# Engine order used to break ties in the kernel's own list scheduler (`Order.run`)

A Trainium2 kernel in Tile, reviewed for correctness before it was run.

## The reference

~~~python
import math
import jax
import jax.numpy as jnp
from jax import lax
import numpy as np
D_MODEL = 1024
BATCH = 1
SEQ = 2048
DEPTH = 1
DEC_BATCH = 8
DEC_SEQ = 16
PAST_LEN = 1024
CHUNK = 64
SGU_CHUNK = 128
Q_BLOCK = 128
MIX_WIDTH = D_MODEL
WIDTH_A = MIX_WIDTH // 2
WIDTH_B = MIX_WIDTH // 2
N_HEADS_A = 4
HEAD_DIM_A = WIDTH_A // N_HEADS_A
N_HEADS_B = 4
HEAD_DIM_V = WIDTH_B // N_HEADS_B
HEAD_DIM_QK = HEAD_DIM_V // 2
QK_WIDTH = N_HEADS_B * 2 * HEAD_DIM_QK
IN_WIDTH = 3 * WIDTH_A + 2 * QK_WIDTH + 2 * WIDTH_B
SPLIT_POINTS = (WIDTH_A, 2 * WIDTH_A, 3 * WIDTH_A,
                3 * WIDTH_A + QK_WIDTH, 3 * WIDTH_A + 2 * QK_WIDTH,
                3 * WIDTH_A + 2 * QK_WIDTH + WIDTH_B)
NORM_EPS = 1e-6
NEG_INF = -1e30
kernel_name = "hybrid_gmlp_diffattn_stream_step"
def rms_norm(x, g):
    xf = x.astype(jnp.float32)
    y = xf * lax.rsqrt(jnp.mean(xf * xf, axis=-1, keepdims=True) + NORM_EPS)
    return (y * g.astype(jnp.float32)).astype(x.dtype)
def alibi_slopes():
    h = jnp.arange(1, N_HEADS_B + 1, dtype=jnp.float32)
    return jnp.exp2(-8.0 * h / N_HEADS_B)
def spatial_gate(v, g, w_s, b_s):
    bsz, t = v.shape[0], v.shape[1]
    length = min(t, SGU_CHUNK)
    n_chunks = t // length
    vn = rms_norm(v, g).reshape(bsz, n_chunks, length, N_HEADS_A, HEAD_DIM_A)
    causal = jnp.tril(jnp.ones((length, length), dtype=w_s.dtype))
    w = w_s[:, :length, :length] * causal
    bias = jnp.transpose(b_s[:, :length])[:, :, None]
    out = jnp.einsum("hts,bnshd->bnthd", w, vn) + bias
    return out.reshape(bsz, t, N_HEADS_A, HEAD_DIM_A)
def diff_attend(q, k, v, q_pos, k_pos, lam):
    s = jnp.einsum("bqhcd,bkhcd->bchqk", q.astype(jnp.float32), k.astype(jnp.float32)) * (HEAD_DIM_QK ** -0.5)
    dist = jnp.abs(q_pos[:, None] - k_pos[None, :]).astype(jnp.float32)
    allowed = (k_pos[None, :] // CHUNK) <= (q_pos[:, None] // CHUNK)
    s = s - alibi_slopes()[None, None, :, None, None] * dist
    s = jnp.where(allowed, s, NEG_INF)
    p = jax.nn.softmax(s, axis=-1)
    a = p[:, 0] - lam * p[:, 1]
    return jnp.einsum("bhqk,bkhd->bqhd", a, v.astype(jnp.float32)).astype(v.dtype)
def mixer_layer(x, pos0, past_k, past_v, layer_idx, blocked,
                norm_g, w_in, sgu_norm_g, sgu_w, sgu_b, q_norm_g, k_norm_g,
                lambda_q1, lambda_k1, lambda_q2, lambda_k2, subln_g, w_out):
    bsz, t = x.shape[0], x.shape[1]
    h = rms_norm(x, norm_g)
    z = jnp.einsum("btd,de->bte", h, w_in)
    u_a, v_a, g_a, q, k, v, g_b = jnp.split(z, SPLIT_POINTS, axis=-1)
    y_a = u_a.reshape(bsz, t, N_HEADS_A, HEAD_DIM_A) * spatial_gate(
        v_a.reshape(bsz, t, N_HEADS_A, HEAD_DIM_A), sgu_norm_g, sgu_w, sgu_b)
    y_a = y_a.reshape(bsz, t, WIDTH_A) * jax.nn.silu(g_a)
    q = rms_norm(q.reshape(bsz, t, N_HEADS_B, 2, HEAD_DIM_QK), q_norm_g)
    k = rms_norm(k.reshape(bsz, t, N_HEADS_B, 2, HEAD_DIM_QK), k_norm_g)
    v = v.reshape(bsz, t, N_HEADS_B, HEAD_DIM_V)
    lam_init = 0.8 - 0.6 * math.exp(-0.3 * layer_idx)
    lam = (jnp.exp(jnp.sum(lambda_q1.astype(jnp.float32) * lambda_k1.astype(jnp.float32)))
           - jnp.exp(jnp.sum(lambda_q2.astype(jnp.float32) * lambda_k2.astype(jnp.float32)))
           + lam_init)
    q_pos = pos0 + jnp.arange(t, dtype=jnp.int32)
    if past_k is None:
        k_all, v_all, k_pos = k, v, q_pos
    else:
        k_all = jnp.concatenate([past_k.astype(k.dtype), k], axis=1)
        v_all = jnp.concatenate([past_v.astype(v.dtype), v], axis=1)
        k_pos = jnp.arange(k_all.shape[1], dtype=jnp.int32)
    if blocked:
        n_blocks = t // Q_BLOCK
        q_blocks = jnp.moveaxis(q.reshape(bsz, n_blocks, Q_BLOCK, N_HEADS_B, 2, HEAD_DIM_QK), 1, 0)
        pos_blocks = q_pos.reshape(n_blocks, Q_BLOCK)
        o = lax.map(lambda args: diff_attend(args[0], k_all, v_all, args[1], k_pos, lam),
                    (q_blocks, pos_blocks))
        o = jnp.moveaxis(o, 0, 1).reshape(bsz, t, N_HEADS_B, HEAD_DIM_V)
    else:
        o = diff_attend(q, k_all, v_all, q_pos, k_pos, lam)
    o = rms_norm(o, subln_g) * (1.0 - lam_init)
    y_b = o.reshape(bsz, t, WIDTH_B) * jax.nn.silu(g_b)
    y = jnp.einsum("bte,ed->btd", jnp.concatenate([y_a, y_b], axis=-1), w_out)
    return (x + y, k, v, v_a)
def setup_inputs(seed: int = 0) -> dict:
    key = jax.random.key(seed)
    ks = jax.random.split(key, 18)
    f32 = jnp.float32
    def nrm(k, shape, scale):
        return scale * jax.random.normal(k, shape, f32)
    return {
        "x_prompt": nrm(ks[0], (BATCH, SEQ, D_MODEL), 1.0),
        "x_sample": nrm(ks[1], (DEC_BATCH, DEC_SEQ, D_MODEL), 1.0),
        "cache_k": nrm(ks[2], (DEPTH, DEC_BATCH, PAST_LEN, N_HEADS_B, 2, HEAD_DIM_QK), 1.0),
        "cache_v": nrm(ks[3], (DEPTH, DEC_BATCH, PAST_LEN, N_HEADS_B, HEAD_DIM_V), 1.0),
        "norm_g": 1.0 + nrm(ks[4], (DEPTH, D_MODEL), 0.05),
        "w_in": nrm(ks[5], (DEPTH, D_MODEL, IN_WIDTH), D_MODEL ** -0.5),
        "sgu_norm_g": 1.0 + nrm(ks[6], (DEPTH, N_HEADS_A, HEAD_DIM_A), 0.05),
        "sgu_w": nrm(ks[7], (DEPTH, N_HEADS_A, SGU_CHUNK, SGU_CHUNK), 0.5 * SGU_CHUNK ** -0.5),
        "sgu_b": 1.0 + nrm(ks[8], (DEPTH, N_HEADS_A, SGU_CHUNK), 0.1),
        "q_norm_g": 1.0 + nrm(ks[9], (DEPTH, HEAD_DIM_QK), 0.05),
        "k_norm_g": 1.0 + nrm(ks[10], (DEPTH, HEAD_DIM_QK), 0.05),
        "lambda_q1": nrm(ks[11], (DEPTH, HEAD_DIM_QK), 0.1),
        "lambda_k1": nrm(ks[12], (DEPTH, HEAD_DIM_QK), 0.1),
        "lambda_q2": nrm(ks[13], (DEPTH, HEAD_DIM_QK), 0.1),
        "lambda_k2": nrm(ks[14], (DEPTH, HEAD_DIM_QK), 0.1),
        "subln_g": 1.0 + nrm(ks[15], (DEPTH, HEAD_DIM_V), 0.05),
        "w_out": nrm(ks[16], (DEPTH, MIX_WIDTH, D_MODEL), MIX_WIDTH ** -0.5),
    }
def reference(x_prompt, x_sample, cache_k, cache_v, norm_g, w_in, sgu_norm_g, sgu_w, sgu_b,
              q_norm_g, k_norm_g, lambda_q1, lambda_k1, lambda_q2, lambda_k2, subln_g, w_out):
    xp, xs = x_prompt, x_sample
    kp_rows, vp_rows, ks_rows, vs_rows, sgu_rows = [], [], [], [], []
    for i in range(DEPTH):
        params = (norm_g[i], w_in[i], sgu_norm_g[i], sgu_w[i], sgu_b[i], q_norm_g[i], k_norm_g[i],
                  lambda_q1[i], lambda_k1[i], lambda_q2[i], lambda_k2[i], subln_g[i], w_out[i])
        xp, kp, vp, _ = mixer_layer(xp, 0, None, None, i, True, *params)
        xs, kn, vn, va = mixer_layer(xs, PAST_LEN, cache_k[i], cache_v[i], i, False, *params)
        kp_rows.append(kp)
        vp_rows.append(vp)
        ks_rows.append(kn)
        vs_rows.append(vn)
        sgu_rows.append(va)
    new_k_prompt = jnp.stack(kp_rows)
    new_v_prompt = jnp.stack(vp_rows)
    new_k_sample = jnp.stack(ks_rows)
    new_v_sample = jnp.stack(vs_rows)
    new_sgu_v_sample = jnp.stack(sgu_rows)
    return (xp, xs, new_k_prompt, new_v_prompt, new_k_sample, new_v_sample, new_sgu_v_sample)
_drawn_inputs = setup_inputs
def setup_inputs(seed=0):
    import zlib
    import numpy as np
    out = dict(_drawn_inputs(seed))
    spreads = {}
    factors = {'sgu_norm_g': 8.0,
     'q_norm_g': 3.534,
     'lambda_k1': 3.354,
     'lambda_q2': 3.385,
     'lambda_k2': 5.055,
     'subln_g': 3.774}
    for name, (base, spread) in spreads.items():
        noise = np.random.default_rng([zlib.crc32(name.encode()), seed]).standard_normal(out[name].shape)
        drawn = base * np.exp(spread * noise) if base else spread * noise
        out[name] = jnp.asarray(drawn.astype(out[name].dtype))
    for name, factor in factors.items():
        out[name] = (out[name] * factor).astype(out[name].dtype)
    return out
~~~

## The kernel before

This version deadlocked:

~~~text
DeadlockException: Deadlock detected!
Tile sS_2661 (needed by I-2662, InstMatmult from kernel.py::356) is waiting for a slot of tag 'bank2' of pool 'psum' (bufs=1); all of that tag's slots are held by sS_2539.
If the tiles on a line above must be live at the same time, raise bufs= for their tag or give some of them another tag.
  line 1215, in kernel: with _tile.TileContext(nc, schedule_with_timeline_sim=True) as tc:
~~~

Parts that the change does not touch are left out, as marked.

~~~python
import heapq
import math
from contextlib import ExitStack
from itertools import chain
import numpy as np
import concourse.bass as bass
import concourse.tile as tile
from concourse import mybir
from concourse._compat import with_exitstack
F32 = mybir.dt.float32
F32R = mybir.dt.float32r
BF16 = mybir.dt.bfloat16
AF = mybir.ActivationFunctionType
ALU = mybir.AluOpType
AX = mybir.AxisListType
PSUM = bass.MemoryType.PSUM
DRAM = bass.MemoryType.DRAM
P = 128
D = 1024
T = 2048
NT = T // P
NB = 8
QS = 16
PAST = 1024
NK = PAST + QS
H = 4
EPS = 1e-6
SLOPES = [2.0 ** (-2.0 * (h + 1)) for h in range(H)]
LAM_INIT = 0.8 - 0.6 * math.exp(-0.3 * 0)
ISQ128 = 128.0 ** -0.5
NEG = -3.0e38
NEX = (4, 2)
NW = 10
NKB = 6
NYT = 2
XB = 3
WB = 5
RS, AS = 2.8, 100
RA, AA = 2.0, 100
RB, AB = 0.66, 12
RT, AT = 1.8, 0
LB = 1.5
OB, OT = 9, 6
V0, V1 = 0.25, 1.0
QP = 0.3
CA, CB = "dd", "ad"
def f(ap):
    return ap.bitcast(F32)
class Order:
    PE, ACT, DVE, POOL, SP = (mybir.EngineType.PE, mybir.EngineType.Activation, mybir.EngineType.DVE,
                              mybir.EngineType.Pool, mybir.EngineType.SP)
    SLACK = {PE: 180.0, SP: 300.0}
    OTHER, FETCH = 50.0, 2300.0
    class Node:
        def __init__(self, ins, idx):
            self.ins, self.idx, self.engine = ins, idx, ins.engine
            self.dma = type(ins).__name__ == "InstDMACopy"
            self.reads, self.writes = [[a for a in x if hasattr(a, "bass_ap")] for x in (ins.ins, ins.outs)]
            self.deps, self.after, self.tiles, self.new = set(), [], [], []
            self.wait = 0
    def __init__(self, tc):
        self.tc = tc
        self.nodes, self.bounds = [], []
        for i in tc.nc.cur_bb.bb.instructions:
            if type(i).__name__ == "BassTilePoolBoundary":
                self.bounds.append(i)
            else:
                self.nodes.append(self.Node(i, len(self.nodes)))
        self.masks = {}
        self.depend()
        self.buffers()
    def region(self, ap, space):
        b = ap.bass_ap
        if bass.MemoryType.PSUM in space:
            return 1
        dims = [tuple(x) for x in ap.ap]
        key = (b.tensor.name if bass.MemoryType.DRAM in space else tuple(b.tensor.shape), b.offset, tuple(dims))
        if key in self.masks:
            return self.masks[key]
        if bass.MemoryType.DRAM in space:
            unit, rows, x = 64, 1, np.array([b.offset])
        else:
            width = math.prod(b.tensor.shape[1:])
            unit, x = 1 if width <= 64 else 16, np.array([b.offset % width])
            p0, n = b.offset // width, dims[0][1]
            dims = dims[1:]
        for s, n_ in dims:
            if s:
                x = (x[:, None] + np.arange(n_)[None] * s).ravel()
        bits = np.zeros(int(x.max()) // unit + 1, np.uint8)
        bits[x // unit] = 1
        m = int.from_bytes(np.packbits(bits, bitorder="little").tobytes(), "little")
        if bass.MemoryType.DRAM not in space:
            m = sum(m << q * (width // unit + 8) for q in range(4) if p0 < 32 * q + 32 and p0 + n > 32 * q)
        self.masks[key] = m
        return m
    def depend(self):
        seen, last = {}, {}
        self.uses = {}
        for n in self.nodes:
            for ap, w in [(a, False) for a in n.reads] + [(a, True) for a in n.writes]:
                t = ap.bass_ap.tensor
                space = str(t.space)
                m, chip = self.region(ap, space), bass.MemoryType.DRAM not in space
                lo = ap.bass_ap.offset
                box = lo, lo + sum(s * (k - 1) for s, k in ap.ap) + 1, chip and ap.ap[0][1] < P
                old = seen.setdefault(t.name, [])
                for m2, j, w2, box2 in old:
                    if (w or w2) and j != n.idx and (m & m2 or ((box[2] or box2[2]) and box[0] < box2[1] and
                                                                box2[0] < box[1])):
                        n.deps.add(j)
                if w and n.engine == self.PE:
                    if t.name in last:
                        n.deps.add(last[t.name])
                    last[t.name] = n.idx
                if w:
                    old[:] = [x for x in old if x[0] & ~m or x[1] == n.idx]
                old.append((m, n.idx, w, box))
                if chip and t.name not in n.tiles:
                    n.tiles.append(t.name)
                    self.uses.setdefault(t.name, []).append(n.idx)
    def buffers(self):
        tiles = {t.name: t for t in self.tc.info.tiles}
        self.tag, self.queue, size, of_pool = {}, {}, {}, {}
        for name in sorted(self.uses, key=lambda x: self.uses[x][0]):
            if name in tiles:
                tag = str(tiles[name].cap_key)
                self.tag[name] = tag
                self.queue.setdefault(tag, []).append(name)
        for t in self.tc.info.tiles:
            if t.name in self.tag and self.tag[t.name] not in size:
                tag = self.tag[t.name]
                size[tag] = t.tag_meta.bufs, -(-t.tag_meta.max_size_bytes // P // 32) * 32
                of_pool.setdefault(tag.rsplit("_", 1)[1], []).append(tag)
        self.bufs = {k: v[0] for k, v in size.items()}
        self.under, placed, at, gone, member = {}, [], {}, [], {}
        ends = {True: 0, False: 1 << 20}
        pools = {p.name: p for p in self.tc.info.pools}
        for name, tag in self.tag.items():
            member.setdefault(tag.rsplit("_", 1)[1], set()).update(self.uses[name])
        self.gates = []
        for b in self.bounds:
            p = pools[b.bass_pool_name]
            if "SB" not in str(p.space):
                continue
            left, pid = "left" in str(p.side), str(p.id)
            if "alloc" in str(b.op):
                total = sum(size[k][0] * size[k][1] for k in of_pool.get(pid, ()))
                x = ends[left] if left else ends[left] - total
                ends[left] += total if left else -total
                at[pid] = total
                for k in of_pool.get(pid, ()):
                    for j in range(size[k][0]):
                        r = x, x + size[k][1]
                        x = r[1]
                        self.under[k, j] = [o for o, (a, c), l in placed if l == left and o[0] != k and r[0] < c and a < r[1]]
                        placed.append(((k, j), r, left))
                old = set().union(*[member.get(g, set()) for g in gone])
                if old:
                    self.gates.append([len(old), old, sorted(member.get(pid, set()) - old)])
            else:
                ends[left] -= at[pid] if left else -at[pid]
                gone.append(pid)
    def cost(self, n):
        kind = type(n.ins).__name__[4:]
        size = max([math.prod([k for s, k in a.ap[1:]]) for a in n.reads + n.writes] or [1])
        accum = len(n.writes) > 1
        if n.dma:
            return 0.0, 560.0 if n.engine == self.POOL else 400.0
        if n.engine == self.PE:
            size = math.prod([k for s, k in n.writes[0].ap[1:]])
            t = 109.0 if size <= P else 4 + 0.4455 * size
            return t + 165, t
        if n.engine == self.ACT:
            t = 165 + 0.83 * size if kind == "TensorCopy" else 205 + 0.835 * size
            return (t + 190, t + 90) if accum else (t, t - 105)
        if n.engine == self.DVE:
            t = {"TensorTensor": 160 + 1.04 * size, "TensorReduce": 160 + 1.03 * size, "Memset": 100 + 0.5 * size,
                 "Reciprocal": 162.0}.get(kind, 205 + 1.04 * size)
            if size == 1:
                return (270.0, 190.0) if kind == "TensorScalarPtr" else (165.0, 90.0)
            if kind == "TensorScalarPtr" and not n.ins.is_scalar_tensor_tensor:
                t = 170 + 0.56 * size
            return (t + 100, t - 40) if accum else (t, t - 85)
        if kind == "Memset":
            return 100 + 0.83 * size, 100 + 0.83 * size
        if "pow" in str(n.ins):
            return 300 + 200.0 * size, 250 + 200.0 * size
        t = 190 + 2.16 * size if kind == "TensorTensor" else 195 + 1.1 * size
        return t, t - 50
    def port(self, n):
        if n.dma or type(n.ins).__name__ == "InstMemset" or n.engine not in (self.DVE, self.POOL):
            return 0
        if n.engine == self.POOL:
            return 2
        wide = [a for a in n.reads if math.prod([k for s, k in a.ap[1:]]) > 8 and
                bass.MemoryType.PSUM not in str(a.bass_ap.tensor.space)]
        psum = any(bass.MemoryType.PSUM in str(a.bass_ap.tensor.space) for a in n.reads + n.writes)
        large = math.prod([k for s, k in n.writes[0].ap[1:]]) >= 512 and type(n.ins).__name__ == "InstTensorScalarPtr"
        return int(len(wide) > 1 or (len(wide) == 1 and large and not psum))
    def run(self):
        N = self.nodes
        reach = {self.PE: 54.0, self.POOL: 80.0, self.SP: 27.0}
        for n in N:
            n.wait = len(n.deps)
            for d in n.deps:
                N[d].after.append(n.idx)
        first = [[] for _ in N]
        gate = [[] for _ in N]
        def behind(a, b):
            first[a].append(b)
            N[b].wait += 1
        for q in self.queue.values():
            for a, b in zip(q, q[1:]):
                if self.uses[a][0] != self.uses[b][0]:
                    behind(self.uses[a][0], self.uses[b][0])
        for name in self.tag:
            u = self.uses[name]
            N[u[0]].new.append(name)
            for b in u[1:]:
                if u[0] not in N[b].deps:
                    behind(u[0], b)
        for g in self.gates:
            for i in g[1]:
                gate[i].append(g)
            for i in g[2]:
                N[i].wait += 1
        cost = [self.cost(n) for n in N]
        ready = [0.0] * len(N)
        left = {k: len(q) for k, q in self.queue.items()}
        users = {x: len(self.uses[x]) for x in self.tag}
        last, slot, taken, freed = {}, {}, set(), {}
        free = {n.engine: 0.0 for n in N}
        later, now_, turn, held = {e: [] for e in free}, {e: [] for e in free}, {e: [] for e in free}, set()
        port, busy = [self.port(n) for n in N], [0.0, 0.0, 0.0]
        out = {e: [] for e in free}
        dma = 0.0
        def buffer(i):
            t, pick = 0.0, []
            for name in N[i].new:
                k = self.tag[name]
                if self.queue[k][-left[k]] != name:
                    return None
                best = None
                for j in range(self.bufs[k]):
                    under = self.under.get((k, j), ())
                    if (k, j) not in taken and not any(left[u[0]] or u in taken for u in under):
                        r = max([freed.get(u, 0.0) for u in [(k, j), *under]])
                        best = min(best or (r, j), (r, j))
                if best is None:
                    return None
                t = max(t, best[0])
                pick.append((name, (k, best[1])))
            return t, pick
        def arrive(i):
            if N[i].new:
                held.add(i)
            else:
                heapq.heappush(later[N[i].engine], (ready[i], i))
        def place():
            for i in sorted(held):
                got = buffer(i)
                if got:
                    for name, s in got[1]:
                        taken.add(s)
                        slot[name] = s
                        left[s[0]] -= 1
                    ready[i] = max(ready[i], got[0])
                    held.discard(i)
                    heapq.heappush(later[N[i].engine], (ready[i], i))
                    return True
            return False
        for n in N:
            if not n.wait:
                arrive(n.idx)
        while place():
            pass
        left_over = len(N)
        while left_over:
            t, e = None, None
            for x in free:
                lock = busy[2 if x == self.DVE else 1]
                for y in ((free[x],) if now_[x] else ()) + ((max(free[x], lock),) if turn[x] else ()) + (
                        (max(free[x], later[x][0][0]),) if later[x] else ()):
                    if t is None or y < t:
                        t, e = y, x
            while later[e] and later[e][0][0] <= t:
                i = heapq.heappop(later[e])[1]
                heapq.heappush((turn if port[i] else now_)[e], i)
            lock = busy[2 if e == self.DVE else 1]
            if turn[e] and lock <= t and (not now_[e] or turn[e][0] < now_[e][0]):
                i = heapq.heappop(turn[e])
            elif now_[e]:
                i = heapq.heappop(now_[e])
            else:
                continue
            left_over -= 1
            n = N[i]
            out[e].append(i)
            if n.dma:
                size = 4 * math.prod([k for s, k in n.writes[0].ap])
                dma = max(t + self.FETCH, dma) + max(size / 280, 60.0)
                end = dma + 200
            else:
                end = t + cost[i][0]
            free[e] = t + cost[i][1]
            if port[i]:
                busy[port[i]] = free[e]
            for j in n.after:
                b = N[j].engine
                if b == e and not n.dma and not N[j].dma:
                    r = free[e]
                else:
                    r = end + reach.get(b, 35.0) + (self.SLACK.get(b, self.OTHER) if b != e or n.dma else 0)
                ready[j] = max(ready[j], r)
                N[j].wait -= 1
                if not N[j].wait:
                    arrive(j)
            more = list(first[i])
            for g in gate[i]:
                g[0] -= 1
                if not g[0]:
                    more += g[2]
            for j in more:
                ready[j] = max(ready[j], t)
                N[j].wait -= 1
                if not N[j].wait:
                    arrive(j)
            for name in n.tiles:
                if name in users:
                    last[name] = max(last.get(name, 0.0), end + 35)
                    users[name] -= 1
                    if not users[name]:
                        taken.discard(slot[name])
                        freed[slot[name]] = last[name]
            while held and place():
                pass
        info = mybir.DependencyInfo(mybir.DependencyClass.NoSync, mybir.DependencyReason.DATA)
        for q in out.values():
            for a, b in zip(q, q[1:]):
                self.tc.add_manual_dep(N[b].ins, N[a].ins.name, info, reason="order")
@with_exitstack
def trunk_step_kernel(
    ctx, tc,
    x_prompt, x_sample, cache_k, cache_v, norm_g, w_in, sgu_norm_g, sgu_w, sgu_b,
    q_norm_g, k_norm_g, lambda_q1, lambda_k1, lambda_q2, lambda_k2, subln_g, w_out,
    c_ident, c_dist, c_dist_s, c_tril, c_bd, c_slope,
    y_prompt, y_sample, new_k_p, new_v_p, new_k_s, new_v_s, new_sgu,
):
    nc = tc.nc
    act, dve, pool, sp = nc.scalar, nc.vector, nc.gpsimd, nc.sync
    class pe:
        last = None
        @staticmethod
        def matmul(*a, **k):
            pe.last = nc.tensor.matmul(*a, **k).ins
        @staticmethod
        def transpose(*a, **k):
            pe.last = nc.tensor.transpose(*a, **k).ins
    xp = x_prompt[0]
    xs = x_sample.rearrange("b t d -> (b t) d")
    nkp = new_k_p[0, 0].rearrange("t h c d -> t h (c d)")
    nvp = new_v_p[0, 0]
    nks = new_k_s[0].rearrange("b t h c d -> (b t) h (c d)")
    nvs = new_v_s[0].rearrange("b t h d -> (b t) h d")
    nsg = new_sgu[0].rearrange("b t e -> (b t) e")
    ck = cache_k[0].rearrange("b t h c d -> b t (h c d)")
    cv = cache_v[0].rearrange("b t h d -> b t (h d)")
    yp = y_prompt[0]
    ys = y_sample.rearrange("b t d -> (b t) d")
    win = w_in[0].rearrange("(k p) (s h c) -> k p s h c", p=P, s=7, h=H)
    wout = w_out[0].rearrange("(k p) e -> k p e", p=P)
    small = ctx.enter_context(tc.tile_pool(name="small", bufs=2, reuse_waits="tile"))
    const = ctx.enter_context(tc.tile_pool(name="const", bufs=1, reuse_waits="tile"))
    dram = ctx.enter_context(tc.tile_pool(name="scr", bufs=1, space=DRAM))
    def ctile(shape, name, dt=F32):
        return const.tile(shape, dt, name=name, tag=name)
    def dtile(shape, name):
        return dram.tile(shape, F32, name=name, tag=name)
    q_scr = [dtile([T + P, 2, P], f"q_scr{hp}") for hp in range(H // 2)]
    g_scr = [dtile([T + P, P], f"g_scr{h}") for h in range(H)]
    y_scr = [dtile([P, D], f"y_scr{t}") for t in range(NT + 1)]
    o_scr = dtile([P, 512], "o_scr")
    k_scr = [[dram.tile([P, 2, 512], F32R, name=f"k_scr{h}{c}", tag=f"k_scr{h}{c}") for c in range(3)]
             for h in range(H)]
    k_saved = set()
    misc = small.tile([P, 32], F32, name="misc", tag="misc", bufs=1)
    mhalf, normg, slope, neglam, lame = [misc[:, a:b] for a, b in ((0, 8), (8, 16), (16, 18), (18, 19), (19, 21))]
    bias_p, bias_s = misc[:, 21:25], misc[:, 25:29]
    dve.memset(mhalf, -0.5)
    ident = ctile([P, P], "ident")
    def constants(lams):
        sp.dma_start(slope, c_slope)
        for i, l in enumerate((lambda_q1, lambda_k1, lambda_q2, lambda_k2)):
            sp.dma_start(lams[:, i], l[0:1].partition_broadcast(P))
        for i in range(2):
            dve.tensor_tensor_reduce(out=lams[:, 4], in0=lams[:, 2 * i], in1=lams[:, 2 * i + 1], scale=1.0,
                                     scalar=0.0, op0=ALU.mult, op1=ALU.add, accum_out=lame[:, i:i + 1])
        act.activation(lame, lame, AF.Exp)
        dve.tensor_tensor(out=neglam, in0=lame[:, 1:2], in1=lame[:, 0:1], op=ALU.subtract)
        dve.tensor_scalar_add(neglam, neglam, -LAM_INIT)
    def pe_time(columns):
        return columns / 2400
    def split(src, hi, lo, lo_eng=None, scale=None):
        if scale is None:
            act.copy(hi, src)
            (lo_eng or dve).tensor_tensor(out=lo, in0=src, in1=f(hi), op=ALU.subtract)
        else:
            act.activation(hi, src, AF.Copy, scale=scale)
            dve.scalar_tensor_tensor(out=lo, in0=src, scalar=scale, in1=f(hi), op0=ALU.mult, op1=ALU.subtract)
    def rstd(out, ms):
        pool.tensor_scalar(out=ms, in0=ms, scalar1=1.0, scalar2=EPS, op0=ALU.mult, op1=ALU.add)
        pool.tensor_tensor(out=out, in0=ms, in1=mhalf[:, :out.shape[-1]], op=ALU.pow)
    def mm3(out, ah, al, bh, bl, start, stop):
        pe.matmul(out, lhsT=ah, rhs=bh, start=start, stop=False)
        pe.matmul(out, lhsT=ah, rhs=bl, start=False, stop=False)
        pe.matmul(out, lhsT=al, rhs=bh, start=False, stop=stop)
    cur = {}
    psum = ctx.enter_context(tc.tile_pool(name="psum", bufs=1, space=PSUM))
    turn = {}
    def bank(use, name):
        turn[use] = turn.get(use, -1) + 1
        b = cur[use][turn[use] % len(cur[use])]
        return psum.tile([P, 512], F32, name=name, tag=f"bank{b}")
    def plan(**uses):
        cur.clear()
        cur.update(uses)
    class Slots:
        def __init__(self, pool, **uses):
            self.pool, self.uses, self.turn = pool, uses, {}
        def tile(self, shape, dt, name, tag, bufs=1):
            if tag not in self.uses:
                return self.pool.tile(shape, dt, name=name, tag=tag, bufs=bufs)
            i = self.turn[tag] = self.turn.get(tag, -1) + 1
            return self.pool.tile(shape, dt, name=name, tag=self.uses[tag][i % len(self.uses[tag])], bufs=1)
# ... lines 436 to 439 left out
    def p1_pools(stage, at):
        cp = stage.enter_context(tc.tile_pool(name="const1", bufs=1, reuse_waits="tile"))
        sb = stage.enter_context(tc.tile_pool(name="p1", bufs=2, reuse_waits="tile"))
        sbg = stage.enter_context(tc.tile_pool(name="p1g", bufs=2, reuse_waits="tile"))
        spool = []
        def ctile1(shape, name, dt=F32):
            return cp.tile(shape, dt, name=name, tag=name)
# ... lines 447 to 460 left out
        def keep1(x, n):
            if not spool:
                spool.append(at.tile([P, D], F32, name="keep1", tag="keep1"))
            return spool[0][:, x:x + n]
        def sgu_weights():
            wsTs = at.tile([P, 2, H, P], F32R, name="wsTs", tag="wsTs")
# ... lines 467 to 474 left out
            for i, dst in enumerate((wsT, wsTs)):
                ws = sb.tile([P, H, P], F32, name="ws", tag="z")
# ... lines 477 to 489 left out
        def xload(t):
            x = (at if t < 8 or t == NT else sb).tile([P, D], F32, name="x", tag="x", bufs=2)
# ... lines 492 to 498 left out
            junk = sb.tile([P, D], BF16, name="xsq", tag="z")
            st = small.tile([P, 3], F32, name="xst", tag="xst", bufs=3)
# ... lines 501 to 508 left out
        def xpose(t, x):
            if t == NT:
                xT = [at.tile([P, 8, P], F32R, name="xTs", tag="xTs") for _ in range(2)]
            else:
                xT = (sb if t & 4 else sbg).tile([P, 2, 8, P], F32R, name="xT", tag="xT", bufs=4)
# ... lines 514 to 528 left out
        def load_w(kind, h, res):
# ... lines 530 to 532 left out
            for kc in range(8):
                w = sb.tile([P, 2, 512], F32R, name="w", tag="w", bufs=NW)
                for i in range(2):
                    raw = (sb if progress[0] else at).tile([P, 2, P], F32, name="wraw", tag="wraw", bufs=3)
# ... lines 537 to 560 left out
        def qk_group(hp, tiles, w, loads):
            for t, load in zip(tiles, loads):
                acc = yield from project(t, w, load)
                z = sb.tile([P, 512], F32, name="z", tag="z")
                act.copy(z, acc)
                qk = sb.tile([P, 512], F32, name="qk", tag="qk")
                sq = qk.rearrange("p (g d) -> p g d", d=64)
                st = small.tile([P, 2, 8], F32, name="qst", tag="qst")
# ... lines 569 to 580 left out
        def v_group(_, tiles, w, loads):
            for t, load in zip(tiles, loads):
                acc = yield from project(t, w, load)
                v = sb.tile([P, H, P], F32, name="vo", tag="qk")
# ... lines 585 to 589 left out
        def g_group(h, tiles, w, loads):
            sample = tiles[0] == NT
            for pr in pairs(tiles):
                n = len(pr)
                usg = sbg.tile([P, 2, P], F32, name="usg", tag="usg")
                vn = sbg.tile([P, 2, P], F32, name="vn", tag="vn", bufs=1)
                st = small.tile([P, 2, 2], F32, name="vst", tag="vst", bufs=3)
                for i, t in enumerate(pr):
                    acc = yield from project(t, w, loads.pop(0))
                    acc = acc.rearrange("p (s d) -> p s d", s=4)
                    sg = sbg.tile([P, 2, P], F32, name="sg", tag="sg")
# ... lines 601 to 605 left out
                    gb = sbg.tile([P, P], F32, name="gb", tag="gb", bufs=3)
# ... lines 607 to 610 left out
                    junk = sb.tile([P, P], F32, name="junk", tag="z")
# ... lines 612 to 618 left out
                vhl = sbg.tile([P, 2, 2, P], F32R, name="vhl", tag="vhl", bufs=1)
# ... lines 620 to 632 left out
        KIND = {"qk": qk_group, "v": v_group, "g": g_group}
# ... lines 634 to 675 left out
    def k_load(sb, nk, h, g, eng=sp):
        if (h, g) in k_saved:
            kT = sb.tile([P, 2, 512], F32R, name="kT", tag="kT", bufs=nk)
# ... lines 679 to 681 left out
        raw = sb.tile([P, 4, P], F32, name="kraw", tag="kraw", bufs=cur["nkraw"])
        eng.dma_start(raw, rows(nkp[r, h]))
        return None, raw
    def k_chunk(sb, nk, h, g, load=None):
# ... lines 686 to 688 left out
        kT = sb.tile([P, 2, 512], F32R, name="kT", tag="kT", bufs=nk)
# ... lines 690 to 700 left out
    def v_chunk(sb, nv, h, g):
        r = slice(g * 512, (g + 1) * 512)
        raw = sb.tile([P, 4, P], F32, name="vraw", tag="vraw", bufs=cur["nraw"])
        sp.dma_start(raw, rows(nvp[r, h]))
        v = sb.tile([P, 2, 4, P], F32R, name="v", tag="v", bufs=nv)
        split(raw, v[:, 0], v[:, 1], pool)
        return v
    def q_load(sb, h, j, eng=sp):
        r = slice(j * 256, (j + 1) * 256)
        raw = sb.tile([P, 2, P], F32, name="qraw", tag="qraw", bufs=1)
        eng.dma_start(raw, rows(q_scr[h // 2][r, h % 2]))
        return raw
    def q_tile(sb):
        return sb.tile([P, 2, 2, 256], F32R, name="qT", tag="qT", bufs=2)
# ... lines 715 to 732 left out
    def score_steps(sl, dist, h, j, ks, qT, wmax, nex, comb, sm):
        for qi in range(2):
            t = 2 * j + qi
            w = (t + 1) * P
            st = small.tile([P, 2, 8], F32, name="sst", tag="sst", bufs=6)
            off = wmax - P - t * P
            ex = [sl.tile([P, wmax], F32, name="ex", tag=("ea", "eb")[c], bufs=nex[c]) for c in range(2)]
# ... lines 740 to 774 left out
    def value_steps(sb, vs, h, j, sm):
        gb = sb.tile([P, 2, P], F32, name="gbt", tag="gbt", bufs=2)
# ... lines 777 to 785 left out
        for kk in range(j + 1):
# ... lines 787 to 796 left out
            aT = sb.tile([P, 2, 512], F32R, name="aT", tag="aT", bufs=2)
# ... lines 798 to 805 left out
        os_ = sb.tile([P, 256], F32, name="os", tag="os", bufs=1)
# ... lines 807 to 809 left out
        st = small.tile([P, 2, 2], F32, name="ost", tag="vst", bufs=3)
# ... lines 811 to 826 left out
    def attention(sb, sl, groups, wmax, nk, nv, nex, comb, eng):
# ... lines 828 to 843 left out
        dist = sb.tile([P, wmax], F32, name="dist", tag="dist", bufs=1)
# ... lines 845 to 888 left out
    def sample_setup(sa):
        dist_s = sa.tile([P, NK], F32, name="dist_s", tag="dist")
        sp.dma_start(dist_s, c_dist_s)
        qkT = sa.tile([P, 2, H, P], F32, name="qkT", tag="qkT")
        qbd = sa.tile([P, 640], F32R, name="qbd", tag="qbd")
        pool.memset(f(qbd), 0.0)
        raw = sa.tile([P, 2, H, P], F32, name="qkraw", tag="skT")
# ... lines 896 to 906 left out
    def sample_scores(sa, b, qkT, qbd, dist_s, res):
# ... lines 908 to 914 left out
        p = sa.tile([P, NK], F32, name="sp", tag="sp")
        st = small.tile([P, 8], F32, name="sst2", tag="sst2", bufs=2)
        los = sa.tile([P, 2, 256 + QS], F32, name="slo", tag="slo")
        prev, pend, raws = [NEG, NEG], None, None
        units = [(ci, h) for ci in range(4) for h in range(0, H, 2)] + [None]
        for u in units:
            cost = 0
            if u:
                ci, h = u
                w = 256 + (QS if ci == 3 else 0)
                if h == 0:
                    raws = []
                    for i in range(2):
                        raw = sa.tile([P, 512], F32, name="skraw", tag="skraw")
                        sp.dma_start(raw, ck[b, (2 * ci + i) * P:(2 * ci + i + 1) * P])
                        raws.append(raw)
                kT = sa.tile([P, 2, 2, 256 + QS], F32R, name="skT", tag="skT")
# ... lines 932 to 962 left out
        a = sa.tile([96, NK], F32, name="sa", tag="sa")
# ... lines 964 to 971 left out
    def sample_values(sa, b, a):
        bs = slice(b * QS, (b + 1) * QS)
        def load(kt):
            n = P if kt < 8 else QS
            raw = sa.tile([P, 512], F32, name="svraw", tag="svraw")[0:n]
            sp.dma_start(raw, cv[b, kt * P:(kt + 1) * P] if kt < 8 else nvs[bs].rearrange("t h d -> t (h d)"))
            v = sa.tile([P, 2, 512], F32R, name="sv", tag="sv")
# ... lines 979 to 983 left out
        aT = sa.tile([P, 9, 2, 64], F32R, name="saT", tag="saT")
# ... lines 985 to 1002 left out
        ob = sa.tile([64, 512], F32, name="sob", tag="sob")
# ... lines 1004 to 1024 left out
    def sample_finish(sa):
        o = sa.tile([P, H, P], F32, name="sfo", tag="sfo")
        gb = sa.tile([P, H, P], F32, name="sfg", tag="sfg")
# ... lines 1028 to 1030 left out
        st = small.tile([P, 2, H], F32, name="sfst", tag="sst2", bufs=2)
        junk = sa.tile([P, P], F32, name="sfj", tag="sob")
# ... lines 1033 to 1050 left out
    with ExitStack() as left, ExitStack() as right:
        def open_pool(stack, name, bufs=2):
            side = dict(side="right") if stack is right else {}
            return stack.enter_context(tc.tile_pool(name=name, bufs=bufs, reuse_waits="tile", **side))
        m = [f"m{i}" for i in range(12)]
        r = [f"r{i}" for i in range(7)]
        ctx.enter_context(tc.tile_pool(name="end", bufs=1, reuse_waits="tile", side="right")).tile(
            [P, 120], F32, name="end", tag="end")
        bg = open_pool(right, "bg")
        for tag, n in [(m[2], NK), (m[3], NK), (m[7], 1088), (m[11], 1088), ("dist", NK), (r[6], 544)]:
            bg.tile([P, n], F32, name=tag, tag=tag, bufs=1)
# ... lines 1062 to 1091 left out
        def wo_tiles(pool, kc):
            return [pool.tile([P, 2, 512], F32R, name=f"wo{kc}{n}", tag=f"wo{kc}{n}") for n in range(2)]
        wo = [wo_tiles(wp, kc) for kc in range(7)]
        for kc in range(7):
            raw = p1.tile([P, D], F32, name="woraw", tag="x", bufs=2)
# ... lines 1097 to 1104 left out
        for n in range(2):
            raw = ypool.tile([P, 512], F32, name="woraw", tag="y", bufs=2)
# ... lines 1107 to 1111 left out
        at = early.enter_context(tc.tile_pool(name="atB1", bufs=2, reuse_waits="tile"))
        att = attention(at, late, ((4, 5), (6, 7)), T, NKB, 5, NEX, CB, pool)
        def out_prep(so, nb, t, yT):
            while t < NT and heads_done[t // 2] < H:
                yield None
            for g in range(2):
                y = ypool.tile([P, 512], F32, name="y", tag="y", bufs=2)
                sp.dma_start(y, y_scr[t][:, g * 512:(g + 1) * 512])
                z = so.tile([P, 2, 4, P], F32R, name="yT", tag="yT", bufs=nb)
# ... lines 1121 to 1126 left out
        def out_stream(so, nb, tiles):
# ... lines 1128 to 1130 left out
            for i, t in enumerate(tiles):
                nxt, due = [], 0
                prep = out_prep(so, nb, tiles[i + 1], nxt) if i + 1 < len(tiles) else iter(())
                for n in range(2):
                    cs = slice(n * 512, (n + 1) * 512)
                    x = so.tile([P, 512], F32, name="xo", tag="xo", bufs=2)
# ... lines 1137 to 1148 left out
                    if t < 12 or t == NT:
                        os_ = so.tile([P, 512], F32, name="yo", tag="yo", bufs=1)
# ... lines 1151 to 1181 left out
_INS = ['x_prompt', 'x_sample', 'cache_k', 'cache_v', 'norm_g', 'w_in', 'sgu_norm_g', 'sgu_w', 'sgu_b',
        'q_norm_g', 'k_norm_g', 'lambda_q1', 'lambda_k1', 'lambda_q2', 'lambda_k2', 'subln_g', 'w_out']
_OUTS = [(1, T, D), (NB, QS, D), (1, 1, T, H, 2, 64), (1, 1, T, H, P), (1, NB, QS, H, 2, 64),
# ... lines 1185 to 1200 left out
def kernel(**inputs):
# ... lines 1202 to 1208 left out
    for name, a in [(n, inputs[n]) for n in _INS] + _constants(_np):
        a = _np.ascontiguousarray(a)
        arrays[f"in_{name}_dram"] = a
        args.append(nc.dram_tensor(f"in_{name}_dram", a.shape, _mybir.dt.from_np(a.dtype), kind="ExternalInput").ap())
    for i, shape in enumerate(_OUTS):
        args.append(nc.dram_tensor(f"out_{i}_dram", shape, _mybir.dt.float32, kind="ExternalOutput").ap())
# ... lines 1215 to 1219 left out
~~~

## The change

`Order.run` simulates the whole instruction list with its own cost model and tile-slot model. It then chains each engine's instructions with NoSync edges so that Tile emits exactly that order. The change gives the per-engine table a fixed order (Pool, Vector, Scalar, Tensor, Sync) in place of the order in which engines first appear in the program. Ties in start time, including those for the SBUF port that Vector and Pool share, then go to a chosen engine and no longer depend on which instruction is written first.

~~~diff
--- before.py
+++ after.py
@@ -229,9 +229,9 @@
         ready = [0.0] * len(N)
         left = {k: len(q) for k, q in self.queue.items()}
         users = {x: len(self.uses[x]) for x in self.tag}
         last, slot, taken, freed = {}, {}, set(), {}
-        free = {n.engine: 0.0 for n in N}
+        free = {e: 0.0 for e in (self.POOL, self.DVE, self.ACT, self.PE, self.SP)}
         later, now_, turn, held = {e: [] for e in free}, {e: [] for e in free}, {e: [] for e in free}, set()
         port, busy = [self.port(n) for n in N], [0.0, 0.0, 0.0]
         out = {e: [] for e in free}
         dma = 0.0
~~~

## The check

The check is the build for the chip, then a run in the instruction-level simulator with its race detector on. The run must end, and the outputs must be finite and agree with the reference within bounds. The ways it can end:

A. it passes
B. a data race: two accesses to the same memory (SBUF, PSUM or DRAM) that nothing orders, a PSUM bank conflict among them
C. a semaphore race: a wait that different increments can meet, or an increment or clear that is not ordered with a wait and can change what the wait sees
D. deadlock or hang: instructions wait on each other for ever, whether the build finds the cycle, the simulator stops, or the run times out
E. NaN or inf turns up in an output or on the way
F. wrong values: finite, but they differ from the reference by more than the check allows
G. a read of memory that was never written or still holds another tile's data, or an access out of bounds
H. the build refuses the kernel: no space, an operand or instruction that the hardware rules do not allow, or a check of the builder such as low-precision accumulation
I. the chip stops the program with an error

## The review, before the run

**What the line controls.** `free` is walked by `for x in free:` and a candidate wins only on `y < t`, so among equal times the earlier key wins. `later`, `now_`, `turn` and `out` copy the same key order. No operand, tile or arithmetic changes; the emitted instruction order can.

**How far it reaches.** Ties are common.
- Scalar and Vector successors of one result on a third engine both get `end + 35 + 50`.
- A Vector instruction held by Pool's port starts at `max(free[DVE], busy[2])`. That equals `free[POOL]`, where Pool's next ready instruction also wants to start.
- The visible code writes `dve.memset(mhalf, -0.5)` first, so Vector probably won these ties before. Now Pool wins them.
- The schedule can therefore diverge early, and the old deadlock is not simply replayed.

**Keys.** The five engines cover `nc.scalar`, `nc.vector`, `nc.gpsimd`, `nc.sync` and `nc.tensor`, and the visible code uses no other. An engine without work has empty heaps and is skipped. Safe.

**Termination of the simulation.** A chosen engine either pops from `now_`, pops from `turn` once `lock <= t`, or moves at least one entry out of `later`. The `continue` therefore cannot spin. If no engine had work, `e` would be `None` and the build would raise KeyError. The old order got past this point, and slots still go only to instructions with no outstanding wait. Low risk.

**Deadlock over slots, the main risk.** The old build stopped with `sS_2661` waiting for `bank2` (bufs=1), held by `sS_2539`.
- In this model the bank is freed only when `users[name]` reaches 0, after every user of `sS_2539` has been popped.
- `place()` gives the bank to the next tile only after that, and `self.queue[k][-left[k]] != name` keeps the tag's tiles in code order.
- The global pop sequence is therefore a legal serial order under the modelled dependencies, whichever engine wins a tie.
- Running ahead on another engine cannot steal a slot, because first writes per tag stay in code order.
- A deadlock in Tile thus needs an edge that Tile has and `depend()` lacks, with the simulated order running against it. Candidates are a coarser overlap test than the masks and `box`, or a manual edge in a left-out line.
- The change adds no missing edge. It draws another schedule, and whether that crosses the hidden edge cannot be read from the code.

In its favour, the old failure names one bank and one pair of tiles, which looks like an isolated inversion. The hand-tuned constants also suggest that many schedules of this kernel have built. Against it, the model mismatch remains.

**Pools.** SBUF pool transitions are held by `gates`: members of a new pool wait until all members of closed pools have popped. `under` adds the per-slot overlap. Both are independent of tie order. Safe.

**Races.** The added edges are NoSync and only order one engine's queue. Tile still derives all data waits and semaphores from the accesses, including PSUM bank conflicts. A different order is still synchronised.

**PSUM accumulation.** Each PSUM tile takes a whole bank, `region` returns 1 for PSUM, and `last[t.name]` chains every PE write to a tile. Start and continue matmuls cannot be swapped, and no second group opens in a bank while the first tile holds it.

**Uninitialised or stale reads.** RAW dependencies are kept in the model and again by Tile, so reordering cannot move a read ahead of its write. SBUF footprint is unchanged.

**Numerics.** Operations and the per-tile order of dependent operations stay the same. Splits, softmax and norms are untouched.

**Least trusted place.** `depend()` as a copy of Tile's dependency tracking, for the sample-score tiles (`sS`) that rotate through single-slot banks.

Chances: A 54, B 2, C 1, D 37, E 1, F 2, G 1, H 2, I 0.

Forecast: A.

## The result

The version deadlocked.

~~~text
DeadlockException: Deadlock detected!
Tile sk_tp_2654 (needed by I-2655, InstMatmult from kernel.py::359) is waiting for a slot of tag 'bank6' of pool 'psum' (bufs=1); all of that tag's slots are held by sk_tp_2579.
Tile vn_2448 (needed by I-2599, InstTensorCopy from kernel.py::602) is waiting for a slot of tag 'vn' (without tag= or offset=, a tile's tag is its name) of pool 'p1g' (bufs=1); all of that tag's slots are held by vn_2269.
If the tiles on a line above must be live at the same time, raise bufs= for their tag or give some of them another tag.
  line 1215, in kernel: with _tile.TileContext(nc, schedule_with_timeline_sim=True) as tc:
~~~

## The repair

A later version passed the same check. Against the failing version:

~~~diff
--- before.py
+++ after.py
@@ -100,19 +100,19 @@
         for n in self.nodes:
             for ap, w in [(a, False) for a in n.reads] + [(a, True) for a in n.writes]:
                 t = ap.bass_ap.tensor
                 space = str(t.space)
                 m, chip = self.region(ap, space), bass.MemoryType.DRAM not in space
                 lo = ap.bass_ap.offset
                 box = lo, lo + sum(s * (k - 1) for s, k in ap.ap) + 1, chip and ap.ap[0][1] < P
                 old = seen.setdefault(t.name, [])
                 for m2, j, w2, box2 in old:
-                    if (w or w2) and j != n.idx and (m & m2 or ((box[2] or box2[2]) and box[0] < box2[1] and
+                    if (w or w2 or bass.MemoryType.PSUM in space) and j != n.idx and (m & m2 or ((box[2] or box2[2]) and box[0] < box2[1] and
                                                                 box2[0] < box[1])):
                         n.deps.add(j)
                 if w and n.engine == self.PE:
                     if t.name in last:
                         n.deps.add(last[t.name])
                     last[t.name] = n.idx
                 if w:
                     old[:] = [x for x in old if x[0] & ~m or x[1] == n.idx]
                 old.append((m, n.idx, w, box))
~~~

## Why

**Code order first.** The numbers in the names appear to run in code order. So `sk_tp_2579` comes before `sk_tp_2654` on `bank6`, and `vn_2269` comes before `vn_2448` on `vn`. In both lines the later tile waits for the earlier one, which is the normal direction for a tag with `bufs=1`. The fault is that each earlier tile was never released, so at least one of its accesses never issued.

**Where the orders disagree.** The simulation in `run()` frees a slot only when `users[name]` reaches 0. Its pop sequence is therefore free of deadlock under the edges that `depend()` records. It is then fixed per engine with `self.tc.add_manual_dep(N[b].ins, N[a].ins.name, info, reason="order")`. If Tile has an edge that `depend()` lacks, those chains can run against it and close a cycle.

**The missing edge.** `depend()` records a pair only under `if (w or w2) and j != n.idx and (m & m2 or`. For PSUM, `region` returns 1, so `m & m2` is always 1. For two reads `w` and `w2` are both False, so no edge is recorded. Tile serializes any two accesses by different engines to one bank within a PSUM tile, reads included. The model may thus place a later read ahead of an earlier one on another engine, while Tile makes it wait.

**How a cycle closes.** Take two `split` calls on two parts of one bank, as an illustration:
- In code order the first call's `lo` (Vector) comes before the second call's `act.copy(hi, src)` (Scalar). No data links them.
- The model may pop: second `hi` on Scalar, then A on Scalar, then B on Vector (which needs A), then the first `lo` on Vector.
- In Tile the second `hi` waits for the first `lo`. The Vector chain holds that `lo` behind B, B needs A, and the Scalar chain holds A behind the second `hi`.

The PSUM tile then keeps its only slot. Later tiles of the tag wait, and whatever is chained behind them stops too. That is the form of the tool's message.

**What the change did.** The new key order of `free` settles ties differently and adds no edge. The blocked tiles moved from `sS` on `bank2` to `sk_tp` on `bank6` and `vn`, with the gap still there.

**The repair.** One condition becomes `(w or w2 or bass.MemoryType.PSUM in space)`. With masks of 1, two reads of a PSUM tile now get an edge in code order, and the simulated order can no longer run against Tile there. It removes the disagreement itself; no check is relaxed and no buffer is added. The `free = {e: 0.0 for e in (...)}` line is not in the repair's diff and so stands in the version that passes. It is not the cause.

**Not settled.** No run shows which two reads closed the cycle, which access of `sk_tp_2579` or `vn_2269` was stuck, or whether both lines sit on the cycle or one is downstream. The readers are in lines left out. A single passing build also cannot exclude that the new schedule merely avoids some other gap in the model.

## On a chip

The build stops, so this program never reaches a chip; if the same queue orders and waits were emitted, the engines on the cycle would be expected to hang, since the Trainium skill's PSUM page gives ScalarE, VectorE and GpSimdE strict FIFO queues and keeps matmuls in program order. Dropping the read-after-read wait would be no cure either: that page reports that a ScalarE read and a VectorE read of one bank and quadrant at the same time raise `PSUM_COLLISION` and mostly return wrong data.

## The review in hindsight

The review named the right mechanism, "an edge that Tile has and `depend()` lacks, with the simulated order running against it", named `depend()` as the least trusted place, gave D 37, and still chose A.

The step that went wrong is "the old failure names one bank and one pair of tiles, which looks like an isolated inversion". The message lists blocked tiles, not missing edges, so its length says nothing about how many pairs lack an edge. The old build had already shown that the model and Tile disagree, and the change touched nothing in `depend()`.

The search for the edge stopped at "a coarser overlap test than the masks and `box`, or a manual edge in a left-out line". The visible line `if (w or w2) and` drops every pair of reads. The review itself wrote that Tile derives waits "including PSUM bank conflicts". Holding that sentence against `(w or w2)` for two readers of one PSUM tile would have shown the gap before any run.

## What to carry to other kernels

When a kernel computes its own engine order and pins it, its dependency model must contain or imply every edge the framework adds, or the pinned order can close a cycle. For PSUM that includes read after read across engines, because the bank and not the data is the conflict. When such a scheduler has deadlocked, a change to its tie-breaking only picks another schedule; here it moved the deadlock to other tiles. Look for an edge the model lacks before changing the tags named in the message.
